# A change to a kernel

A Trainium2 kernel in Tile. Each change is traced through the code before it is run; then its result is given, and at the end why.

## The inputs

From the reference program:

~~~python
D_MODEL = 1024
BATCH = 1
SEQ = 128
DEPTH = 2
DEC_BATCH = 1
DEC_SEQ = 1024
PAST_LEN = 128
GRID_W = 64
N_EVEN = (DEPTH + 1) // 2
N_ODD = DEPTH // 2
EPS = 1e-6
H_A = 4
DH_A = D_MODEL // 8
W_A = H_A * DH_A
CHUNK_A = 128
FORGET_BIAS = 3.0
HQ_B = 8
HKV_B = 2
G_B = HQ_B // HKV_B
DH_B = D_MODEL // 16
W_B = HQ_B * DH_B
QBLOCK = 128
ROPE_THETA = 10000.0
H_C = 16
DH_C = D_MODEL // 16
W_C = H_C * DH_C
WIN_R_MAX = 8
WIN_C = 16
EVEN_SIZES = (W_A, W_A, W_A, W_A, 4 * H_A, W_B, HKV_B * DH_B, HKV_B * DH_B, W_A + W_B)
IN_EVEN = 4 * W_A + 4 * H_A + W_B + 2 * HKV_B * DH_B + W_A + W_B
IN_ODD = 4 * W_C
kernel_name = 'hybrid_mlstm_gqa_natten_diffusion_step'
_drawn_inputs = setup_inputs
def setup_inputs(seed: int = 0) -> dict:
    key = jax.random.key(seed)
    ks = jax.random.split(key, 32)
    nrm = lambda k, shape, s=1.0: s * jax.random.normal(k, shape, jnp.float32)
    gate_offset = jnp.tile(jnp.repeat(jnp.array([0.0, FORGET_BIAS], jnp.float32), H_A), 2)
    return {
        'x_prompt': nrm(ks[0], (BATCH, SEQ, D_MODEL)),
        'x_sample': nrm(ks[1], (DEC_BATCH, DEC_SEQ, D_MODEL)),
        'state_mlstm_C': nrm(ks[2], (DEC_BATCH, N_EVEN, 2, H_A, DH_A, DH_A), 0.1),
        'state_mlstm_n': nrm(ks[3], (DEC_BATCH, N_EVEN, 2, H_A, DH_A), 0.1),
        'state_mlstm_m': nrm(ks[4], (DEC_BATCH, N_EVEN, 2, H_A)),
        'cache_gqa_k': nrm(ks[5], (DEC_BATCH, N_EVEN, HKV_B, PAST_LEN, DH_B)),
        'cache_gqa_v': nrm(ks[6], (DEC_BATCH, N_EVEN, HKV_B, PAST_LEN, DH_B)),
        'cache_na_k': nrm(ks[7], (DEC_BATCH, N_ODD, H_C, PAST_LEN, DH_C)),
        'cache_na_v': nrm(ks[8], (DEC_BATCH, N_ODD, H_C, PAST_LEN, DH_C)),
        'c': nrm(ks[9], (DEC_BATCH, D_MODEL)),
        'c_ctx': nrm(ks[10], (D_MODEL,)),
        'w_mod': nrm(ks[11], (DEPTH, D_MODEL, 3 * D_MODEL), 0.5 * D_MODEL ** -0.5),
        'b_mod': nrm(ks[12], (DEPTH, 3 * D_MODEL), 0.01),
        'g_pre': 1.0 + nrm(ks[13], (DEPTH, D_MODEL), 0.05),
        'g_post': 1.0 + nrm(ks[14], (DEPTH, D_MODEL), 0.05),
        'w_in_ab': nrm(ks[15], (N_EVEN, D_MODEL, IN_EVEN), D_MODEL ** -0.5),
        'b_gates_ab': gate_offset + nrm(ks[16], (N_EVEN, 4 * H_A), 0.1),
        'g_hnorm_a': 1.0 + nrm(ks[17], (N_EVEN, W_A), 0.05),
        'g_qnorm_b': 1.0 + nrm(ks[18], (N_EVEN, DH_B), 0.05),
        'g_knorm_b': 1.0 + nrm(ks[19], (N_EVEN, DH_B), 0.05),
        'w_out_ab': nrm(ks[20], (N_EVEN, W_A + W_B, D_MODEL), (W_A + W_B) ** -0.5),
        'w_in_c': nrm(ks[21], (N_ODD, D_MODEL, IN_ODD), D_MODEL ** -0.5),
        'rpb_c': nrm(ks[22], (N_ODD, H_C, 2 * WIN_R_MAX - 1, 2 * WIN_C - 1), 0.1),
        'w_out_c': nrm(ks[23], (N_ODD, W_C, D_MODEL), W_C ** -0.5),
    }
def setup_inputs(seed=0):
    import zlib
    import numpy as np
    out = dict(_drawn_inputs(seed))
    spreads = {}
    factors = {'state_mlstm_C': 5.92,
     'state_mlstm_n': 21.922,
     'state_mlstm_m': 6.874,
     'cache_gqa_k': 8.0,
     'cache_gqa_v': 6.962,
     'g_post': 2.746,
     'g_hnorm_a': 4.561,
     'g_qnorm_b': 8.0,
     'rpb_c': 4.813}
    for name, (base, spread) in spreads.items():
        noise = np.random.default_rng([zlib.crc32(name.encode()), seed]).standard_normal(out[name].shape)
        drawn = base * np.exp(spread * noise) if base else spread * noise
        out[name] = __import__('jax').numpy.asarray(drawn.astype(out[name].dtype))
    for name, factor in factors.items():
        out[name] = (out[name] * factor).astype(out[name].dtype)
    return out
~~~

## The kernel

This version passes the check below. Parts that the changes do not touch are left out, as marked.

~~~python
from contextlib import ExitStack, contextmanager
import numpy as np
import concourse.bass as bass
import concourse.tile as tile
from concourse import mybir
from concourse._compat import with_exitstack
F32 = mybir.dt.float32
F32R = mybir.dt.float32r
AF = mybir.ActivationFunctionType
ALU = mybir.AluOpType
AX = mybir.AxisListType
PSUM = bass.MemoryType.PSUM
DRAM = bass.MemoryType.DRAM
P = 128
D = 1024
KB = D // P
T = 1152
NT = 9
NC = 3
CW = 384
HA = 4
DHB = 64
EPS = 1e-6
NEG = -1e30
NSLOT = 34
BANKS = {"pj": 2, "s": 3, "tr": 1, "ptr": 1, "o": 1}
TOKG = ((2576, 256, "kv"), (2064, 256, "q0"), (2320, 256, "q1"))
def chunk_order(d):
    return list(range(8)) if d == 0 else list(range(7, -1, -1))
class Kern:
    def __init__(self, ctx, tc, a, dbg):
        self.tc, self.nc, self.a, self.dbg = tc, tc.nc, a, dbg
        mk = lambda n, **k: ctx.enter_context(tc.tile_pool(name=n, bufs=1, **k))
        self.cp = mk("const")
        self.up = mk("slots")
        self.wp = mk("stage")
        self.sp = mk("small")
        self.dp = mk("scratch", space=DRAM)
        self.pp = mk("psum", space=PSUM)
        self.uid = 0
        self.flip = 0
        self.turn = self.turn5 = 0
    @contextmanager
    def phase(self, n, *tags):
        with self.tc.tile_pool(name=self.name(n), bufs=1, reuse_waits="tile") as tp:
            self.tp = tp
            for t in tags:
                self.t(*t)
            yield
    def name(self, n):
        self.uid += 1
        return f"{n}_{self.uid}"
    def u(self, shape, dt=F32, n="u"):
        return self.up.tile(shape, dt, tag="u", bufs=NSLOT, name=self.name(n))
    def ytile(self):
        return self.up.tile([P, T], F32, tag="y", bufs=1, name=self.name("y"))
    def st(self, shape, dt=F32, n="st"):
        return self.wp.tile(shape, dt, tag="st", bufs=3, name=self.name(n))
    def t(self, tag, bufs, shape, dt=F32):
        return self.tp.tile(shape, dt, tag=tag, bufs=bufs, name=self.name(tag))
    def sm(self, w, n="sm"):
        return self.sp.tile([P, w], F32, tag=f"sm{(w + 15) // 16}", bufs=16, name=self.name(n))
    def smg(self, w):
        return self.sp.tile([P, 4], F32, tag="smg", bufs=16, name=self.name("smg"))[:, :w]
    def const(self, shape, n, dt=F32):
        return self.cp.tile(shape, dt, tag=n, name=n)
    def ps(self, tag, dt=F32):
        return self.pp.tile([P, 512], dt, tag=tag, bufs=BANKS[tag], name=self.name(tag))
    def evac(self, out, in_):
        self.flip ^= 1
        if self.flip:
            self.nc.scalar.copy(out, in_)
        else:
            self.nc.vector.tensor_copy(out, in_)
    def flipped(self, out, in_):
        self.nc.tensor.transpose(out, in_, self.ident)
    def split(self, hi, lo, src, eng_hi=None, eng_lo=None):
        nc = self.nc
        if eng_hi is nc.vector:
            nc.vector.tensor_copy(hi, src)
        else:
            nc.scalar.copy(hi, src)
        (eng_lo or nc.gpsimd).tensor_tensor(lo, src, hi.bitcast(F32), ALU.subtract)
    def raw(self):
        return self.wp.tile([P, D], F32, tag="raw", bufs=2, name=self.name("raw"))
    def weights(self, src, vec=False, raw=None):
        nc = self.nc
        if raw is None:
            raw = self.raw()
            nc.sync.dma_start(raw, src)
        hi = self.u([P, D], F32R, "whi")
        lo = self.u([P, D], F32R, "wlo")
        self.split(hi, lo, raw, eng_hi=nc.vector if vec == "hi" else None, eng_lo=nc.vector if vec is True else None)
        return hi, lo
    def rstd(self, out, ss, n):
        nc = self.nc
        w = ss.shape[-1]
        nc.gpsimd.tensor_scalar(out, ss, 1.0 / n, EPS, ALU.mult, ALU.add)
        nc.gpsimd.tensor_tensor(out, out, self.mhalf[:, :w], ALU.pow)
    def setup(self):
# ... lines 101 to 125 left out
        self.csd = self.dp.tile([2 * KB, P], F32, name="csd")
# ... lines 127 to 132 left out
        self.x1d = self.dp.tile([T, D], F32, name="x1d")
        self.ggd = self.dp.tile([2, KB, 2, P], F32, name="ggd")
        self.rbd = self.dp.tile([2, NT, 8, P], F32, name="rbd")
        self.yd = self.dp.tile([8, P, T], F32, name="yd")
        self.gzd = self.dp.tile([4, P, T], F32, name="gzd")
    def mod_load(self, g):
        ws = []
        for q in range(4):
            wm = self.u([P, 2, 512], n="wm")
            self.nc.sync.dma_start(wm.rearrange("p a b -> p (a b)"), self.a["w_mod"][g, :, q * D : (q + 1) * D])
            ws.append(wm)
        return ws
    def mod_group(self, ws):
        nc = self.nc
        pm = self.ps("pj")
        for q, wm in enumerate(ws):
            for kk in range(2):
                k = 2 * q + kk
                b = 32 * (k % 4)
                nc.tensor.matmul(pm[b : b + 32, :], self.cT[:, k, :], wm[:, kk, :], start=k < 4, stop=k >= 4, tile_position=(0, b))
        acc = self.st([P, 512], n="acc")
        self.evac(acc, pm)
        return acc
    def mod_first(self, kind, g, ws):
        nc = self.nc
        m = (self.shift, self.scale)[kind][0]
        acc = self.mod_group(ws)
        p2 = self.ps("tr")
        for j in range(4):
            nc.tensor.matmul(p2[:, 2 * j : 2 * j + 2], acc[:, j * P : (j + 1) * P], self.sel, start=True, stop=True)
        nc.vector.tensor_copy(m[:, 4 * g : 4 * g + 4, :], p2[:, 0:8].rearrange("p (b r) -> p b r", r=2))
        self.mod_end(m, 0, kind, 4 * g, 4 * g + 4)
# ... lines 165 to 178 left out
    def mods_rest(self):
# ... lines 180 to 182 left out
        for hf in range(2):
            cb = self.t("cb", 1, [P, 2, 512])
            nc.sync.dma_start(cb.rearrange("p r (k f) -> p r k f", f=P), self.csd.rearrange("(o r k) f -> o r k f", o=1, r=2)[:, :, 4 * hf : 4 * hf + 4, :].to_broadcast([P, 2, 4, P]))
            for q in range(16):
                w = self.u([P, 2, 512], n="wm")
                nc.sync.dma_start(w.rearrange("p b k -> p (b k)"), a["w_modT"][hf, q])
                for b in range(2):
                    for r in range(2):
                        nc.vector.tensor_tensor_reduce(junk, w[:, b, :], cb[:, r, :], 1.0, 0.0, ALU.mult, ALU.add, mp[:, hf, q // 4, 2 * (q % 4) + b, r : r + 1])
                yield
        for j, (l, kind) in enumerate(((0, 2), (1, 0), (1, 1), (1, 2))):
            m = self.const([P, KB, 2], f"mod{l}{kind}")
            nc.vector.tensor_tensor(m, mp[:, 0, j], mp[:, 1, j], ALU.add)
            self.mod_end(m, l, kind)
            if kind < 2:
                (self.shift, self.scale)[kind][l] = m
    def chunk(self, n):
        return [(self.u([P, 3, CW], F32R, n + "h"), self.u([P, 3, CW], F32R, n + "l")) for _ in range(3)]
    def norm_in(self, xt, tmp, xn, eng=None):
        nc = self.nc
        ss = self.sm(1)
        nc.scalar.activation(tmp, xt, AF.Square, accum_out=ss)
        rs = self.sm(1)
        self.rstd(rs, ss, D)
        (eng or nc.vector).tensor_scalar(xn, xt, rs, 1.0, ALU.mult, ALU.mult)
    def norm_chunk(self, l, h, c, xn, ks, bank, pool=(1, 4, 6)):
        nc = self.nc
        sh, sc = self.shift[l], self.scale[l]
        for k in ks:
# ... lines 212 to 215 left out
            for r, s in ((0, slice(0, CW)),) if c < 2 else ((0, slice(0, 2 * P)), (1, slice(2 * P, CW))):
# ... lines 217 to 219 left out
                else:
                    nc.vector.tensor_scalar(full[:, s], pt[:, s], s1, s2, ALU.mult, ALU.add)
            hh, hl = self.act(h, k, c)
            self.split(hh, hl, full, eng_lo=nc.gpsimd if k in pool else nc.vector)
    def norm_out(self, l, h, i, xn, full):
        nc = self.nc
        r = 0 if i < 8 else 1
        sh, sc = self.shift[l], self.scale[l]
        for g in range(2):
            pt = self.ps(("tr", "ptr")[g])
            for j in range(4):
                k = 4 * g + j
                self.flipped(pt[:, j * P : (j + 1) * P], xn[:, k * P : (k + 1) * P])
            for j in range(4):
                k = 4 * g + j
                o, s1, s2 = pt[:, j * P : (j + 1) * P], sc[:, k, r : r + 1], sh[:, k, r : r + 1]
                if j % 2:
                    nc.scalar.activation(full[:, k, :], o, AF.Identity, scale=s1, bias=s2)
                else:
                    nc.vector.tensor_scalar(full[:, k, :], o, s1, s2, ALU.mult, ALU.add)
        o = (i % 3) * P
        for kt, (hh, hl) in enumerate(h[i // 3]):
            n = 3 if kt < 2 else 2
            f = full[:, 3 * kt : 3 * kt + n, :]
            self.split(hh[:, :n, o : o + P], hl[:, :n, o : o + P], f, eng_lo=(nc.gpsimd, nc.vector, nc.vector)[kt])
    def act(self, h, k, c, lo=0, hi=CW):
        hh, hl = h[c][k // 3]
        return hh[:, k % 3, lo:hi], hl[:, k % 3, lo:hi]
    def feat(self, h, w, evac, chunks=range(NC)):
        for c in chunks:
            ps = self.ps("pj")
            self.feat_part(ps, h, w, c, range(KB))
            evac(c, ps[:, :CW])
    def feat_part(self, ps, h, w, c, ks):
        nc = self.nc
        whi, wlo = w
        for k in ks:
            hh, hl = self.act(h, k, c)
            a, b = whi[:, k * P : (k + 1) * P], wlo[:, k * P : (k + 1) * P]
            nc.tensor.matmul(ps[:, :CW], a, hh, start=k == 0, stop=False)
            nc.tensor.matmul(ps[:, :CW], a, hl, start=False, stop=False)
            nc.tensor.matmul(ps[:, :CW], b, hh, start=False, stop=k == KB - 1)
    def tok(self, h, i, rhs, width):
        c, o = i // 3, (i % 3) * P
        return self.rows_by(lambda k: self.act(h, k, c, o, o + P), rhs, width)
    def rows_by(self, lhs, rhs, width):
        nc = self.nc
        ps = self.ps("pj")
        for k in range(KB):
            hh, hl = lhs(k)
            a, b = rhs(k)
            nc.tensor.matmul(ps[:, :width], hh, a, start=k == 0, stop=False)
            nc.tensor.matmul(ps[:, :width], hh, b, start=False, stop=False)
            nc.tensor.matmul(ps[:, :width], hl, a, start=False, stop=k == KB - 1)
        return ps[:, :width]
    def silu_gate(self, out, ps):
        nc = self.nc
        th = self.st([P, CW], n="th")
        nc.scalar.activation(th, ps, AF.Tanh, scale=0.5)
        nc.gpsimd.tensor_scalar(th, th, 0.5, 0.5, ALU.mult, ALU.add)
        nc.vector.tensor_tensor(out, th, ps, ALU.mult)
    def gates_proj(self, h):
        nc, a = self.nc, self.a
        raw = self.st([P, KB, 16], n="graw")
        nc.sync.dma_start(raw.rearrange("p a b -> p (a b)"), a["w_gate"])
        wg = self.u([P, KB, 64], F32R, "wg")
        nc.vector.memset(wg.bitcast(F32), 0.0)
        self.split(wg[:, :, 0:16], wg[:, :, 32:48], raw)
        gT = self.u([16, T], n="gT")
        def part(ps, c, ks):
            for k in ks:
                hh, hl = self.act(h, k, c)
                nc.tensor.matmul(ps[:64, :CW], wg[:, k, :], hh, start=k == 0, stop=False)
                nc.tensor.matmul(ps[:64, :CW], wg[:, k, :], hl, start=False, stop=k == KB - 1)
        def end(c, ps):
            cross = self.st([16, CW], n="cross")
            nc.scalar.copy(cross, ps[32:48, :CW])
            for o, x, y in self.rows(gT, c, ps[0:16, :CW], cross):
                nc.vector.tensor_tensor(o, x, y, ALU.add)
        return gT, part, end
    def gates(self, gT):
# ... lines 301 to 305 left out
        line = self.t("line", 1, [1, 5, 72])
# ... lines 307 to 324 left out
        for kind in range(2):
            pt = self.ps("tr")
            nc.tensor.transpose(pt[:72, :P], asm[:, kind].rearrange("p a b -> p (a b)"), self.ident)
            r = next(g72)
            nc.vector.tensor_scalar(r, pt[:72, :P], bg[:72, kind : kind + 1], None, ALU.add)
            rows.append(r)
        li, fg = rows
        lf = next(g72)
# ... lines 333 to 338 left out
        nc.vector.memset(cst, 1.0)
        nc.vector.tensor_tensor_scan(b, cst, lf, 0.0, ALU.mult, ALU.add)
        A, WK, F, M, W = (q5[:, j, :] for j in range(5))
        nc.vector.tensor_tensor(A, li, b, ALU.subtract)
# ... lines 343 to 357 left out
        for i in range(NT):
# ... lines 359 to 362 left out
            for s, order in dirs:
                c = order[i] if i < 8 else 8
                if i != 7:
                    o = minn[:, order[i + 1], s] if i < 7 else mout[:, c, s]
                    nc.vector.tensor_tensor(o, mout[:, c, s], bl[:, c, s], ALU.add)
        nc.sync.dma_start(a["out_m"], mout[:, 8, :])
        ast = line[:, 4]
        v1 = lambda t: t.rearrange("p c r -> p (c r)")
        nc.vector.tensor_tensor(ast, v1(minn), v1(amax), ALU.max)
        nc.vector.tensor_tensor(ast, v1(minn), ast, ALU.subtract)
# ... lines 373 to 384 left out
        nc.scalar.activation(W, M, AF.Exp, bias=mi[:72, 0:1], scale=-1.0)
        nc.scalar.activation(WK, A, AF.Exp, bias=mi[:72, 1:2])
        f = next(g72)
        nc.vector.tensor_tensor(f, b, M, ALU.add)
        nc.scalar.activation(F, f, AF.Exp, scale=-1.0)
        pt = self.ps("tr")
# ... lines 391 to 408 left out
    def states(self):
        nc, a = self.nc, self.a
        n0 = self.t("n0", 1, [8, P])
        nc.sync.dma_start(n0, a["n0"])
        pt = self.ps("tr")
        nc.tensor.transpose(pt[:, :8], n0, self.ident[:8, :8])
        self.n0T = self.const([P, 8], "n0T")
        nc.vector.tensor_copy(self.n0T, pt[:, :8])
    def by_cols(self, t):
        return t.rearrange("p (j r c) -> p j r c", r=16, c=8)
    def by_rows(self, t):
        return t.rearrange("p (r j c) -> p r j c", j=8, c=8)
    def rows(self, out, c, *ins):
        n = 3 if c < 2 else 2
        o = out[:, : 8 * P].rearrange("p (r j c) -> p j r c", j=8, c=8)[:, 3 * c : 3 * c + n]
        yield (o, *(self.by_cols(x[:, : n * P]) for x in ins))
        if c == 2:
            yield (out[:, 8 * P :], *(x[:, 2 * P :] for x in ins))
    def cols(self, t, ch):
        if ch == 8:
            return t[:, 8 * P :]
        return t[:, : 8 * P].rearrange("p (j r c) -> p r j c", j=8, r=16)[:, 2 * ch : 2 * ch + 2]
    def mlstm_proj(self, hd):
# ... lines 432 to 438 left out
        def tok3(src, dst):
            for g in range(NC):
                pt = self.ps("ptr")
                for i in range(3):
                    s = (3 * g + i) * P
                    self.flipped(pt[:, i * P : (i + 1) * P], src[:, s : s + P])
                self.evac(dst[:, 3 * g : 3 * g + 3, 0:P], pt[:, :CW].rearrange("p (a b) -> p a b", b=P))
        def qev(c, ps):
            for o, x in self.rows(qT, c, ps):
                self.evac(o, x)
        def kev(c, ps):
            for o, x in self.rows(kT, c, ps):
                nc.scalar.activation(o, x, AF.Copy, scale=float(P) ** -0.5)
            if c == 2:
                tok3(kT, k)
        def vev(c, ps):
            for o, x in self.rows(vT, c, ps):
                self.evac(o, x)
            if c == 2:
                nc.vector.memset(v[:, :, P], 1.0)
                tok3(vT, v)
        def oev(c, ps):
            g = gt[:, c * CW : (c + 1) * CW]
            nc.scalar.activation(g, ps, AF.Tanh, scale=0.5)
            nc.gpsimd.tensor_scalar(g, g, 1.0, self.ghn[:, hd : hd + 1], ALU.add, ALU.mult)
        def zev(c, ps):
            z = self.st([P, CW], n="z")
            self.silu_gate(z, ps)
            g = gt[:, c * CW : (c + 1) * CW]
            nc.vector.tensor_tensor(g, g, z, ALU.mult)
        return (qT, kT, k, v, gt), (qev, kev, vev, oev, zev)
    def mlstm(self, hd, qT, kT, k, v, gt):
        nc, a = self.nc, self.a
# ... lines 472 to 483 left out
        def update(chs):
            kw = self.t("kw", 2, [P, 2, P])
            for d in range(2):
                nc.gpsimd.tensor_tensor(kw[:, d, :], k[:, chs[d], :], nat[:, 1, chs[d], 4 * d + hd : 4 * d + hd + 1].to_broadcast([P, P]), ALU.mult)
            pu = self.ps("o")
            for d in range(2):
                nc.tensor.matmul(pu[:, d * P1 : (d + 1) * P1], kw[:, d, :], v[:, chs[d], :], start=True, stop=True)
            return [pu[:, d * P1 : (d + 1) * P1] for d in range(2)]
        for i in range(7):
            up = update([order[d][i] for d in range(2)])
            for d in range(2):
                ch, nx = order[d][i], order[d][i + 1]
                nc.vector.scalar_tensor_tensor(cs[d][:, nx, :], cs[d][:, ch, :], self.ast[:, ch, 4 * d + hd : 4 * d + hd + 1], up[d], ALU.mult, ALU.add)
        y = self.ytile()
        for g in range(NC):
            e = self.t("e", 3, [P, 2, CW])
            wb = self.t("e", 3, [P, 2, CW])
            for t, j in ((e, 0), (wb, 1)):
                for d in range(2):
                    src = self.rbd[j : j + 1, 3 * g : 3 * g + 3, 4 * d + hd, :]
                    nc.sync.dma_start(t[:, d, :].rearrange("p (c l) -> p c l", l=P), src.to_broadcast([P, 3, P]))
            for d in range(2):
                ev = e[:, d, :].rearrange("p (c l) -> p c l", l=P)
                av = nat[:, 0, 3 * g : 3 * g + 3, 4 * d + hd, None].to_broadcast([P, 3, P])
                nc.gpsimd.tensor_tensor(ev, av, ev, ALU.subtract)
                s = 1 if d == 0 else -1
# ... lines 510 to 512 left out
            ql = qT[:, g * CW : (g + 1) * CW]
            nc.vector.tensor_tensor(wb, wb, ql[:, None, :].to_broadcast([P, 2, CW]), ALU.mult)
            pst = self.ps("s")
            for i in range(3):
                s = (3 * g + i) * P
                nc.tensor.matmul(pst[:, i * P : (i + 1) * P], kT[:, s : s + P], qT[:, s : s + P], start=True, stop=True)
            nc.vector.tensor_tensor(e, e, pst[:, None, :CW].to_broadcast([P, 2, CW]), ALU.mult)
            po = [self.ps("s") for _ in range(2)]
            for i in range(3):
# ... lines 522 to 537 left out
            for d in range(2):
                pv = po[d][:, : 3 * P1].rearrange("p (c l) -> p c l", l=P1)
                nc.vector.tensor_tensor((hs, hb)[d], pv[:, :, 0:P], den[:, 3 * d : 3 * d + 3, None].to_broadcast([P, 3, P]), ALU.mult)
            nc.vector.tensor_tensor(hs, hs, hb, ALU.add)
            ss = self.sm(3)
            for i in range(3):
                nc.scalar.activation(hb[:, i, :], hs[:, i, :], AF.Square, accum_out=ss[:, i : i + 1])
            rs = self.sm(3)
            self.rstd(rs[:, :3], ss[:, :3], P)
            nc.gpsimd.tensor_tensor(hs, hs, rs[:, :3, None].to_broadcast([P, 3, P]), ALU.mult)
            pt = self.ps("tr")
            for i in range(3):
# ... lines 550 to 568 left out
    def gqa_tables(self):
        nc, a = self.nc, self.a
        self.rope = self.u([P, 2, NT, DHB], n="rope")
        nc.sync.dma_start(self.rope.rearrange("p a b c -> p (a b c)"), a["rope"])
        self.gqk = self.const([P, 2, DHB], "gqk")
        for j, nm in enumerate(("g_qn", "g_kn")):
            nc.sync.dma_start(self.gqk[:, j, :], a[nm].to_broadcast([P, DHB]))
        nc.vector.tensor_scalar(self.gqk[:, 0, :], self.gqk[:, 0, :], 0.125, None, ALU.mult)
    def norm_rope(self, ps, nh, j, i):
# ... lines 578 to 580 left out
        sq, x, t, t2 = (buf[:, q, :w] for q in range(4))
        hv = lambda x: x.rearrange("p (h d) -> p h d", d=DHB)
        nc.scalar.activation(sq, ps, AF.Square)
        nc.vector.tensor_tensor(hv(x), hv(ps), self.gqk[:, j, None, :].to_broadcast([P, nh, DHB]), ALU.mult)
        ss = self.sm(nh)
        nc.vector.reduce_sum(ss[:, :nh], hv(sq), axis=AX.X)
        rs = self.sm(nh)
        self.rstd(rs[:, :nh], ss[:, :nh], DHB)
        nc.vector.tensor_tensor(hv(t), hv(x), self.rope[:, 0, i, None, :].to_broadcast([P, nh, DHB]), ALU.mult)
        v5 = lambda x: x.rearrange("p (h x y z) -> p h x y z", x=2, y=2, z=16)
        sn = self.rope[:, 1, i, :].rearrange("p (x y z) -> p x y z", x=2, y=2)
        for hf in range(2):
            nc.vector.tensor_tensor(v5(t2)[:, :, :, hf, :], v5(x)[:, :, :, 1 - hf, :], sn[:, None, :, hf, :].to_broadcast([P, nh, 2, 16]), ALU.mult)
        nc.gpsimd.tensor_tensor(t, t, t2, ALU.add)
        nc.gpsimd.tensor_tensor(hv(t), hv(t), rs[:, :nh, None].to_broadcast([P, nh, DHB]), ALU.mult)
        return hv(t)
    def gqa_weights(self, g):
        a = self.a
        return [self.weights(a["w_tok"][g, :, q * D : (q + 1) * D], True) for q in range(2)]
    def key_stack(self, k, cols, bufs):
        nc = self.nc
        kd = self.t("kd", bufs, [P, 4, 2, DHB], F32R)
        hi = kd[:, 0:2, 0, :]
        nc.scalar.copy(hi, k)
        nc.gpsimd.tensor_tensor(kd[:, 2, :, :], k, hi.bitcast(F32), ALU.subtract)
        nc.vector.tensor_copy(kd[:, 0:2, 1, :], hi.bitcast(F32))
        pt = self.ps("ptr", F32R)
        for j in range(3):
            nc.tensor.transpose(pt[:, j * P : (j + 1) * P], kd[:, j].rearrange("p a b -> p (a b)"), self.identr)
        cols(pt[:, : 3 * P].bitcast(F32))
    def gqa_kv(self, h, w):
        nc, a = self.nc, self.a
        rhs = lambda k: tuple(x[:, (k % 4) * 256 : (k % 4 + 1) * 256] for x in w[k // 4])
        self.Kst = [self.u([P, T], F32R, n="Kst") for _ in range(3)]
        self.KstP = self.const([P, 3, P], "KstP", F32R)
# ... lines 616 to 631 left out
            def put(pt):
                if i == 8:
                    self.evac(self.KstP.rearrange("p a b -> p (a b)"), pt)
                else:
                    s = (8 if i == NT else i) * P
                    for j in range(3):
                        self.evac(self.Kst[j][:, s : s + P], pt[:, j * P : (j + 1) * P])
            self.key_stack(k, put, 3)
        return ahead
    def gqa_q(self, h, g, w, Qs, early):
        nc = self.nc
        ahead = None
        rhs = lambda k: tuple(x[:, (k % 4) * 256 : (k % 4 + 1) * 256] for x in w[k // 4])
        Q = []
        for i in range(NT):
            if i == NT - 4:
                ahead = self.gqa_weights(2) if g == 0 else self.gqa_gate(0)
            if i >= NT - 2 and g:
                q0 = Qs[0][0][:, i - NT + 2]
                early.append(self.gqa_scores([q0[:, hh] for hh in range(2)], 0, lambda s: self.u(s, n="pr")))
            ps = self.tok(h, i, rhs, 256)
            q = self.norm_rope(ps, 4, 0, i)
# ... lines 654 to 659 left out
            if i % 2 == 0:
                Q.append(self.u([P, 2, 4, P], F32R, n="Q"))
            self.evac(Q[-1][:, i % 2].rearrange("p a b -> p (a b)"), pt.bitcast(F32))
        return Q, ahead
    def zb(self, h):
        nc, a = self.nc, self.a
        for j in range(4):
            gz = self.u([P, T], n="gz")
            w = self.weights(a["w_ab"][20 + j], True)
            if j == 3:
                ahead = self.gqa_weights(0)
            self.feat(h, w, lambda c, ps: self.silu_gate(gz[:, c * CW : (c + 1) * CW], ps))
            nc.sync.dma_start(self.gzd[j], gz)
        return ahead
    def gqa_terms(self, q, kv, K, o=slice(None)):
        b = slice(kv * DHB, (kv + 1) * DHB)
        return (q, K[kv][:, o]), (q[b], K[2][b, o])
    def gqa_scores(self, Q, kv, new):
        nc = self.nc
        prs = []
        zero = self.zero[:, 0:1].to_broadcast([P, CW])
        for hh in range(2):
            pr = new([P, NC, CW])
            m3 = self.smg(3)
            for c in range(NC):
                s = self.ps(['s', 's', 's'][self.turn5 % 3])
                self.turn5 += 1
                for part, (x, y) in enumerate(self.gqa_terms(Q[hh], kv, self.Kst, slice(c * CW, (c + 1) * CW))):
                    nc.tensor.matmul(s[:, :CW], x, y, start=part == 0, stop=part == 1)
                nc.vector.tensor_tensor_reduce(pr[:, c, :], s[:, :CW], zero, -1.0, -NEG, ALU.add, ALU.min, m3[:, c : c + 1])
            nm = self.smg(1)
            nc.vector.tensor_reduce(nm, m3, AX.X, ALU.min)
# ... lines 692 to 694 left out
            for c in range(NC):
                nc.gpsimd.tensor_scalar(pr[:, c, :], pr[:, c, :], r, 1.0, ALU.mult, ALU.mult)
            prs.append(pr)
        return prs
    def gqa_apply(self, prs, V, po):
        nc = self.nc
        for c in range(NC):
            pts = []
            for hh in range(2):
# ... lines 704 to 710 left out
                else:
                    nc.scalar.copy(pt, tr[:, :CW])
                pts.append(pt)
            for m in range(3):
                kt = 3 * c + m
# ... lines 716 to 718 left out
    def gqa_gate(self, j):
        gz = self.u([P, T], n="gz")
        self.nc.sync.dma_start(gz, self.gzd[j])
        return gz
    def gqa_pair(self, Q, j, between, early, gz):
        nc = self.nc
        kv = j // 2
        V = lambda t: t[..., kv * DHB : (kv + 1) * DHB]
        y = self.ytile()
        for c in range(NC):
            po = self.ps("o")
            for t in range(3):
                i = 3 * c + t
                q = [Q[kv][i // 2][:, i % 2, 2 * (j % 2) + hh, :] for hh in range(2)]
                o = po[:, t * P : (t + 1) * P]
                if i < 8:
                    prs = early.pop(0) if early else self.gqa_scores(q, kv, lambda s: self.t("pr", 4, s))
                    self.gqa_apply(prs, V(self.V), o)
                    next(between, None)
                else:
                    self.ctx_unit([self.gqa_terms(x, kv, [self.KstP[:, j] for j in range(3)]) for x in q], [V(self.VP)] * 2, o, ("pt", 4, [P, CW]))
            self.put_y(4 + j, c, po, gz, y)
        return y
    def put_y(self, k, c, po, gz, y):
        nc = self.nc
        o = slice(c * CW, (c + 1) * CW)
        nc.vector.tensor_tensor(y[:, o], po[:, :CW], gz[:, o], ALU.mult)
        if k < KB - 1:
            nc.sync.dma_start(self.yd[k, :, o], y[:, o])
    def ctx_unit(self, S, V, po, tmp):
        nc = self.nc
        pr = self.t(*tmp)[:, : 2 * P].rearrange("p (h k) -> p h k", h=2)
        nm, s = self.sm(2), []
        for hh in range(2):
            s.append(self.ps("s")[:, :P])
            for part, (x, y) in enumerate(S[hh]):
                nc.tensor.matmul(s[hh], x, y, start=part == 0, stop=part == 1)
            nc.vector.reduce_max(nm[:, hh : hh + 1], s[hh], axis=AX.X, negate=True)
        r = self.sm(2)
        for hh in range(2):
            nc.scalar.activation(pr[:, hh, :], s[hh], AF.Exp, bias=nm[:, hh : hh + 1], accum_out=r[:, hh : hh + 1])
        nc.vector.reciprocal(r[:, :2], r[:, :2])
        nc.gpsimd.tensor_tensor(pr, pr, r[:, :2, None].to_broadcast([P, 2, P]), ALU.mult)
        tr = self.ps("tr")
        for hh in range(2):
            self.flipped(tr[:, hh * P : (hh + 1) * P], pr[:, hh, :])
        pt = self.t(*tmp)[:, : 2 * P]
        self.evac(pt, tr[:, : 2 * P])
        for hh in range(2):
            b = hh * DHB
            nc.tensor.matmul(po[b : b + DHB, :], V[hh], pt[:, hh * P : (hh + 1) * P], start=True, stop=True, tile_position=(0, b))
    def load_y(self, i, last=None, now=True):
        nc = self.nc
        n = KB - (last is not None)
        o = slice(i * P, (i + 1) * P)
        y = self.wp.tile([P, KB, P], F32, tag="raw", bufs=2, name=self.name("y"))
        nc.sync.dma_start(y[:, :n], self.yd[:n, :, o].rearrange("k p t -> p k t"))
        hi = self.u([P, KB, P], F32R, "yh")
        lo = self.u([P, KB, P], F32R, "yl")
        self.split(hi[:, :n], lo[:, :n], y[:, :n], eng_lo=(nc.gpsimd, nc.vector)[i % 2])
        if n < KB:
            self.late_y = lambda: self.split(hi[:, n], lo[:, n], last[:, o], nc.vector, nc.vector)
            if now:
                self.late_y()
        return hi, lo
    def w_out(self, l, j):
        return self.weights(self.a["w_out"][l, j], j % 2)
    def out_half(self, y, w, n, o, ss):
        nc = self.nc
        part = lambda x, k: x[:, (k % 2) * 512 : (k % 2 + 1) * 512]
        ps = self.rows_by(lambda k: (y[0][:, k], y[1][:, k]), lambda k: tuple(part(x, k) for x in w[4 * n + k // 2]), 512)
        oh = o[:, n * 512 : (n + 1) * 512]
        nc.scalar.activation(oh, ps, AF.Square, accum_out=ss[:, n : n + 1])
        nc.vector.tensor_copy(oh, ps)
    def out_end(self, o, ss, xt, out_ap):
        nc = self.nc
        rs = self.sm(1)
        nc.vector.tensor_tensor(rs, ss[:, 0:1], ss[:, 1:2], ALU.add)
        self.rstd(rs, rs, D)
        nc.vector.scalar_tensor_tensor(o, o, rs, self.gg, ALU.mult, ALU.mult)
        nc.vector.tensor_tensor(xt, xt, o, ALU.add)
        nc.sync.dma_start(out_ap, xt)
    def load_gg(self, l, r, gg):
        nc = self.nc
        self.gg = gg
        nc.sync.dma_start(self.gg, self.ggd[l : l + 1, :, r, :].to_broadcast([P, KB, P]))
        self.gg = self.gg.rearrange("p k f -> p (k f)")
    def na_proj(self, h, p):
        nc, a = self.nc, self.a
        W = lambda b: self.weights(a["w_c"][4 * p + b])
        two = lambda t: t[2 * p : 2 * p + 2].rearrange("h t d -> t h d")
        v2 = lambda t: t.rearrange("p (h d) -> p h d", d=DHB)
        vc = self.t("vc", 2, [P, P])
        nc.sync.dma_start(v2(vc), two(a["nv"]))
        kc = self.st([P, 2, DHB], n="kc")
        nc.sync.dma_start(kc, two(a["nk"]))
        kx = self.t("kx", 2, [P, 3, P], F32R)
        self.key_stack(kc, lambda pt: self.evac(kx.rearrange("p a b -> p (a b)"), pt), 1)
        gz = self.u([P, T], n="gz")
        zev = lambda c, ps: self.silu_gate(gz[:, c * CW : (c + 1) * CW], ps)
        if p < 7:
            self.feat(h, W(3), zev)
        v = self.u([P, NT, P], n="v")
        def vev(c, ps):
            vT = self.st([P, CW], n="vT")
            self.evac(vT, ps)
            pt = self.ps("ptr")
            for i in range(3):
                self.flipped(pt[:, i * P : (i + 1) * P], vT[:, i * P : (i + 1) * P])
            nc.vector.tensor_copy(v[:, 3 * c : 3 * c + 3, :].rearrange("p a b -> p (a b)"), pt[:, :CW])
        q = [self.u([P, T], F32R, n="q") for _ in range(2)]
        def qev(c, ps):
            o = slice(c * CW, (c + 1) * CW)
            for hh in range(2):
                b = hh * DHB
                hi, lo = q[hh][b : b + DHB, o], q[hh][DHB - b : 2 * DHB - b, o]
                nc.scalar.activation(hi, ps[b : b + DHB], AF.Copy, scale=0.125)
                nc.vector.scalar_tensor_tensor(lo, ps[b : b + DHB], 0.125, hi.bitcast(F32), ALU.mult, ALU.subtract)
        k = [self.u([P, T], F32R, n="k") for _ in range(2)]
        kl = self.u([P, T], F32R, n="kl")
        kp = self.st([P, P], n="kp")
        def kev(c, ps):
            o = slice(c * CW, (c + 1) * CW)
            for hh in range(2):
                b = slice(hh * DHB, hh * DHB + DHB)
                r = slice(DHB - hh * DHB, 2 * DHB - hh * DHB)
                nc.scalar.copy(k[hh][b, o], ps[b])
                nc.vector.tensor_tensor(kl[b, o], ps[b], k[hh][b, o].bitcast(F32), ALU.subtract)
                nc.sync.dma_start(k[hh][r, o].bitcast(F32), k[hh][b, o].bitcast(F32))
            if c == 2:
                nc.vector.tensor_copy(kp, ps[:, 256:])
                tr = self.ps("ptr")
                self.flipped(tr[:, :P], kp)
                ko = self.st([P, P], n="ko")
                nc.vector.tensor_copy(ko, tr[:, :P])
                nc.sync.dma_start(two(a["out_nk"]), v2(ko))
        self.feat(h, W(2), vev)
        nc.sync.dma_start(two(a["out_nv"]), v2(v[:, 8, :]))
        late = []
        if p < 7:
            self.feat(h, W(0), qev)
            self.feat(h, W(1), kev)
        else:
            self.feat(h, W(1), kev)
            wq, wz = W(0), W(3)
            late = [lambda w=w, e=e, c=c: self.feat(h, w, e, [c]) for c in range(NC) for w, e in ((wq, qev), (wz, zev))]
        def terms(hh, j, j0, j1):
            b = slice(hh * DHB, hh * DHB + DHB)
            qs, ks = slice(j * P, (j + 1) * P), slice(j0 * P, (j1 + 1) * P)
            return (q[hh][:, qs], k[hh][:, ks]), (q[hh][b, qs], kl[b, ks])
        return (q, terms, v, gz, kx, vc), late
    def na_pair(self, p, q, terms, v, gz, kx, vc):
        nc, a = self.nc, self.a
        bias = []
        for hh in range(2):
            b = self.u([P, T], n="bias")
            nc.sync.dma_start(b, a["na_bias"][2 * p + hh])
            bias.append(b)
        y = self.ytile()
        for c in range(NC):
            po = self.ps("o")
            for t in range(3):
                if t:
                    yield y
                j = 3 * c + t
                o = po[:, t * P : (t + 1) * P]
                if j < 8:
                    self.na_unit(q, terms, v, kx, vc, bias, j, o, p == 7)
                else:
                    self.ctx_unit([terms(hh, 8, 8, 8) for hh in range(2)], [v[:, 8, 0:DHB], v[:, 8, DHB:]], o, ("pt", 4, [P, 512]))
            self.put_y(p, c, po, gz, y)
            yield y
    def na_unit(self, q, terms, v, kx, vc, bias, j, po, alone):
        nc = self.nc
        j0, j1 = max(j - 1, 0), min(j + 1, 7)
        nl = (j1 - j0 + 1) * P
        n = nl + P
        lo, co, bo = (0, nl, 0) if j == 0 else (P, 0, 256 if j < 7 else 768)
        pts = []
        for hh in range(2):
            qs = q[hh][:, j * P : (j + 1) * P]
            s = self.ps("s")
# ... lines 901 to 906 left out
            nm = self.sm(1)
            nc.vector.tensor_tensor_reduce(x, s[:, :n], bias[hh][:, bo : bo + n], -1.0, -NEG, ALU.add, ALU.min, nm)
            r = self.sm(1)
            nc.scalar.activation(x, x, AF.Exp, bias=nm, scale=-1.0, accum_out=r)
# ... lines 911 to 916 left out
            self.evac(pt[:, :n], tr[:, :n])
            pts.append(pt)
        nk = n // P
        for i in range(nk):
# ... lines 921 to 924 left out
    def run(self):
        nc, a = self.nc, self.a
        x = lambda i: a["x_sample"][i * P : (i + 1) * P, :] if i < 8 else a["x_prompt"]
        W = lambda hd, b: self.weights(a["w_ab"][5 * hd + b])
        with self.phase("front"):
            self.setup()
            xs = []
            def load(i):
                xt = self.raw() if i in (4, 5) else self.u([P, D], n="x")
                nc.sync.dma_start(xt, x(i))
                xs.append(xt)
            def scale(i):
                self.norm_in(xs[i], self.t("x", 3, [P, D]), xs[i], nc.gpsimd if 3 <= i < 6 else None)
            def norm(c, ks, *banks):
                self.norm_chunk(0, h, c, xs[3 * c : 3 * c + 3], ks, lambda k: banks[k % len(banks)], (1, 4, 6) if c else (6,))
            for kind in range(2):
                (self.shift, self.scale)[kind][0] = self.const([P, KB, 2], f"mod0{kind}")
# ... lines 942 to 950 left out
            pr, evs = self.mlstm_proj(0)
            w = [W(0, 0), self.weights(a["w_ab"][1], "hi")]
            wm = [self.mod_load(g) for g in (1, 3)]
            raw = self.u([P, D], n="raw")
            nc.sync.dma_start(raw, a["w_ab"][2])
            norm(0, range(4), "ptr", "s", "s", "s")
            w.append(self.weights(None, raw=raw))
            acc = [self.ps("o")] + [self.ps("s") for _ in range(3)]
            part = [gpart] + [lambda ps, c, ks, w=w: self.feat_part(ps, h, w, c, ks) for w in w]
            for b in range(4):
                part[b](acc[b], 0, range(4))
# ... lines 962 to 971 left out
            for c in range(NC):
                for b in range(4):
                    ps = self.ps("pj") if c else acc[b]
                    part[b](ps, c, range(0 if c else 4, KB))
                    (evs[b - 1] if b else gend)(c, ps[:, :CW])
                    if c == 1 and b == 0:
                        norm(2, range(KB), "tr", "ptr")
        rest = iter(())
        def blocks(hd, evs, bs):
            for b in bs:
                w = W(hd, b)
                for c in range(NC):
                    self.feat(h, w, evs[b], [c])
                    next(rest, None)
        with self.phase("a"):
            self.gates(gT)
            self.states()
            blocks(0, evs, (3, 4))
            nxt, evs = self.mlstm_proj(1)
            blocks(1, evs, (0, 1))
        with self.phase("mlstm", ("c0", 1, [P, 2, P]), ("e", 3, [P, 2, CW])):
            rest = self.mods_rest()
            for hd in range(HA):
                self.mlstm(hd, *pr)
                if hd < HA - 1:
                    pr = nxt
                    blocks(hd + 1, evs, (2, 3, 4))
                    if hd < HA - 2:
                        nxt, evs = self.mlstm_proj(hd + 2)
                        blocks(hd + 2, evs, (0, 1))
            for _ in rest:
                pass
            self.gqa_tables()
        with self.phase("g", ("nr", 3, [P, 4, 256]), ("kd", 3, [P, 2, 2, 2, DHB], F32R)):
            w = self.gqa_kv(h, self.zb(h))
            Q, early = [], []
            for g in range(2):
                q, w = self.gqa_q(h, g, w, Q, early)
                Q.append(q)
        gz, w = w, []
        with self.phase("gqa"):
            ahead = (w.append(self.w_out(0, k)) for k in range(KB))
            for j in range(4):
                last = self.gqa_pair(Q, j, ahead if j >= 2 else iter(()), early, gz)
                gz = self.gqa_gate(j + 1) if j < 3 else None
        h = []
        with self.phase("out0"):
            new = lambda: self.t("x", 5, [P, D])
            ys = [self.load_y(i, last) for i in range(2)]
            for c in range(NC):
                tiles = range(3 * c, 3 * c + 3)
                if c < 2:
                    h.append(self.chunk("h"))
                else:
                    os = [(new(), self.sm(2)) for _ in tiles]
                    for i in tiles:
                        if i + 2 < NT:
                            ys.append(self.load_y(i + 2, last))
                        self.out_half(ys[i], w, 0, *os[i % 3])
                    h.append(self.chunk("h"))
                for i in tiles:
                    if i in (0, 8):
                        self.load_gg(0, i // 8, self.t("gg", 1, [P, KB, P]))
                    if c < 2:
                        ys.append(self.load_y(i + 2, last))
                    xt = new()
                    nc.sync.dma_start(xt, x(i))
                    o, ss = (new(), self.sm(2)) if c < 2 else os[i % 3]
                    for n in range(c // 2, 2):
                        self.out_half(ys[i], w, n, o, ss)
                    self.out_end(o, ss, xt, self.x1d[i * P : (i + 1) * P, :])
                    self.norm_in(xt, o, o)
                    self.norm_out(1, h, i, o, xt.rearrange("p (k t) -> p k t", t=P))
        with self.phase("na"):
            for p in range(8):
                tiles, late = self.na_proj(h, p)
                unit = self.na_pair(p, *tiles)
                if p < 7:
                    for _ in unit:
                        pass
            w, ys = [], []
            def out(i):
                if i in (0, 8):
                    self.load_gg(1, i // 8, self.u([P, KB, P], n="gg"))
                if i + 1 < NT:
                    ys.append(self.load_y(i + 1, last))
                xt = self.u([P, D], n="x")
                nc.sync.dma_start(xt, self.x1d[i * P : (i + 1) * P, :])
                o, ss = self.u([P, D], n="o"), self.sm(2)
                for n in range(2):
                    self.out_half(ys[i], w, n, o, ss)
                self.out_end(o, ss, xt, a["out_ys"][i * P : (i + 1) * P, :] if i < 8 else a["out_yp"])
            late[0]()
            late[1]()
            for j, last in enumerate(unit):
                for f in late[2 * j + 2 : 2 * j + 4]:
                    f()
                for k in range(3 * j, min(3 * j + 3, KB)):
                    w.append(self.w_out(1, k))
                if j == 0:
                    ys = [self.load_y(0, last, False)]
                if j == 2:
                    self.late_y()
                if j in (4, 6):
                    out(j // 2 - 2)
            for i in range(2, NT):
                out(i)
@with_exitstack
def tile_kernel(ctx: ExitStack, tc: tile.TileContext, dbg=None, **a):
    Kern(ctx, tc, a, dbg).run()
def _by_cols(t):
    return np.ascontiguousarray(t.reshape(16, 8, 8, -1).transpose(1, 0, 2, 3)).reshape(t.shape)
def _by_rows(t):
    return np.ascontiguousarray(t.reshape(8, 16, 8, -1).transpose(1, 0, 2, 3)).reshape(t.shape)
def _rope_tables():
    f32 = np.float32
    t = _by_cols(np.arange(1024))
    row, col = (t // 64).astype(f32), (t % 64).astype(f32)
    q = DHB // 4
    freqs = (f32(10000.0) ** (-np.arange(q, dtype=f32) / f32(q))).astype(f32)
    ar, ac = row[:, None] * freqs, col[:, None] * freqs
    cos = np.concatenate([np.cos(ar), np.cos(ar), np.cos(ac), np.cos(ac)], 1)
    sin = np.concatenate([-np.sin(ar), np.sin(ar), -np.sin(ac), np.sin(ac)], 1)
    cos = np.concatenate([cos, np.ones((P, DHB))], 0)
    sin = np.concatenate([sin, np.zeros((P, DHB))], 0)
    tab = np.stack([cos, sin]).astype(f32).reshape(2, NT, P, DHB)
    return np.ascontiguousarray(tab.transpose(2, 0, 1, 3).reshape(P, 2 * NT * DHB))
def _consts():
    c = np.zeros((P, 258), np.float32)
    c[:, :P] = np.eye(P)
    c[:, P : 2 * P] = np.eye(P)[::-1]
    for p in range(P):
        if p % 32 < 2:
            c[p, 2 * P + p % 32] = 1.0
    return c
def _bias_index():
    WR, WC, R, G = 8, 16, 16, 64
    def part(j, j0, j1):
        q = np.arange(P)
        qr, qc = q // 8, 8 * j + q % 8
        kk = np.arange((j1 - j0 + 1) * P)
        kr, kc = (kk % P) // 8, 8 * (j0 + kk // P) + kk % 8
        rs = np.clip(qr - WR // 2, 0, R - WR)[:, None]
        cs = np.clip(qc - WC // 2, 0, G - WC)[:, None]
        ok = (kr >= rs) & (kr < rs + WR) & (kc >= cs) & (kc < cs + WC)
        ix = (kr[None] - qr[:, None] + WR - 1) * (2 * WC - 1) + kc[None] - qc[:, None] + WC - 1
        return np.where(ok, ix, -1)
    zero = np.full((P, P), -2)
    return np.concatenate([part(0, 0, 1), zero, part(3, 2, 4), zero, part(7, 6, 7)], 1)
def _blocks(w, cols, width=P):
    return np.stack([w[:, c : c + width].reshape(KB, P, width).transpose(1, 0, 2).reshape(P, KB * width) for c in cols])
def layout(i):
# ... lines 1124 to 1135 left out
    a["b_gates"] = np.tile(g["b_gates_ab"].reshape(2, 2, 4).transpose(0, 2, 1).reshape(8, 2), (NT, 1))
# ... lines 1137 to 1146 left out
    a["w_out"] = wo.transpose(0, 4, 1, 3, 2, 5).reshape(2, KB, P, D)
    a["w_c"] = _blocks(g["w_in_c"][0], [b * D + p * P for p in range(8) for b in range(4)])
    ix = _bias_index()
    rpb = g["rpb_c"][0].reshape(16, -1)
# ... lines 1151 to 1154 left out
OUTS = {
# ... lines 1156 to 1165 left out
SHAPES = [(1, P, D), (1, 1024, D), (1, 1, 2, 4, P, P), (1, 1, 2, 4, P), (1, 1, 2, 4), (1, 1, 2, P, DHB), (1, 1, 2, P, DHB), (1, 1, 16, P, DHB), (1, 1, 16, P, DHB)]
def finish(o):
    o = [np.asarray(x) for x in o]
    o[1] = _by_rows(o[1])
    return tuple(x.reshape(s) for x, s in zip(o, SHAPES))
def kernel(**inputs):
# ... lines 1172 to 1175 left out
    for n, v in layout(inputs).items():
        arrays[f"in_{n}_dram"] = v
        args[n] = nc.dram_tensor(f"in_{n}_dram", v.shape, F32, kind="ExternalInput").ap()
    for i, (n, shape) in enumerate(OUTS.items()):
        args[n] = nc.dram_tensor(f"out_{i}_dram", shape, F32, kind="ExternalOutput").ap()
# ... lines 1181 to 1185 left out
~~~

## The check

Each version is built for the chip and then run in the instruction-level simulator with its race detector on. The run must end, and the outputs must be finite and agree with the reference within bounds. A version can fail by a data race, a semaphore race, a deadlock, NaN or inf, wrong values, a read of memory that it has not written, or a refusal by the build. The simulator fills memory that was never written with NaN and refuses most reads of bytes that still belong to an earlier tile. Tile gives a tile its slot at its first write; tiles of one tag take their slots in the order in which the code first writes them, while other ready work may be reordered; a deadlock over slots is found when the kernel is built.

## Change 1, to the kernel above

~~~diff
--- before.py
+++ after.py
@@ -783,29 +783,30 @@
         return hi, lo
     def w_out(self, l, j):
         return self.weights(self.a["w_out"][l, j], j % 2)
-    def out_half(self, y, w, n, o, ss):
+    def out_half(self, y, w, n, o, ss, gg):
         nc = self.nc
         part = lambda x, k: x[:, (k % 2) * 512 : (k % 2 + 1) * 512]
         ps = self.rows_by(lambda k: (y[0][:, k], y[1][:, k]), lambda k: tuple(part(x, k) for x in w[4 * n + k // 2]), 512)
         oh = o[:, n * 512 : (n + 1) * 512]
         nc.scalar.activation(oh, ps, AF.Square, accum_out=ss[:, n : n + 1])
-        nc.vector.tensor_copy(oh, ps)
+        nc.vector.tensor_tensor(oh, ps, gg[:, n * 512 : (n + 1) * 512], ALU.mult)
     def out_end(self, o, ss, xt, out_ap):
         nc = self.nc
         rs = self.sm(1)
         nc.vector.tensor_tensor(rs, ss[:, 0:1], ss[:, 1:2], ALU.add)
         self.rstd(rs, rs, D)
-        nc.vector.scalar_tensor_tensor(o, o, rs, self.gg, ALU.mult, ALU.mult)
-        nc.vector.tensor_tensor(xt, xt, o, ALU.add)
+        nc.vector.scalar_tensor_tensor(xt, o, rs, xt, ALU.mult, ALU.add)
         nc.sync.dma_start(out_ap, xt)
     def load_gg(self, l, r, gg):
-        nc = self.nc
-        self.gg = gg
-        nc.sync.dma_start(self.gg, self.ggd[l : l + 1, :, r, :].to_broadcast([P, KB, P]))
-        self.gg = self.gg.rearrange("p k f -> p (k f)")
-    def na_proj(self, h, p):
+        self.nc.sync.dma_start(gg.rearrange("p (k f) -> p k f", f=P), self.ggd[l : l + 1, :, r, :].to_broadcast([P, KB, P]))
+        return gg
+    def na_weights(self, p, b, raw=None):
+        if raw is not None:
+            self.nc.sync.dma_start(raw, self.a["w_c"][4 * p + b])
+        return self.weights(self.a["w_c"][4 * p + b], raw=raw)
+    def na_proj(self, h, p, w):
         nc, a = self.nc, self.a
-        W = lambda b: self.weights(a["w_c"][4 * p + b])
+        W = lambda b: self.na_weights(p, b)
         two = lambda t: t[2 * p : 2 * p + 2].rearrange("h t d -> t h d")
         v2 = lambda t: t.rearrange("p (h d) -> p h d", d=DHB)
         vc = self.t("vc", 2, [P, P])
@@ -817,7 +818,7 @@
         gz = self.u([P, T], n="gz")
         zev = lambda c, ps: self.silu_gate(gz[:, c * CW : (c + 1) * CW], ps)
         if p < 7:
-            self.feat(h, W(3), zev)
+            self.feat(h, w[0] or W(3), zev)
         v = self.u([P, NT, P], n="v")
         def vev(c, ps):
             vT = self.st([P, CW], n="vT")
@@ -852,7 +853,7 @@
                 ko = self.st([P, P], n="ko")
                 nc.vector.tensor_copy(ko, tr[:, :P])
                 nc.sync.dma_start(two(a["out_nk"]), v2(ko))
-        self.feat(h, W(2), vev)
+        self.feat(h, w[1] or W(2), vev)
         nc.sync.dma_start(two(a["out_nv"]), v2(v[:, 8, :]))
         late = []
         if p < 7:
@@ -1014,6 +1015,7 @@
             for j in range(4):
                 last = self.gqa_pair(Q, j, ahead if j >= 2 else iter(()), early, gz)
                 gz = self.gqa_gate(j + 1) if j < 3 else None
+        gg = [self.load_gg(0, 0, self.raw())]
         h = []
         with self.phase("out0"):
             new = lambda: self.t("x", 5, [P, D])
@@ -1027,39 +1029,40 @@
                     for i in tiles:
                         if i + 2 < NT:
                             ys.append(self.load_y(i + 2, last))
-                        self.out_half(ys[i], w, 0, *os[i % 3])
+                            gg.append(self.load_gg(0, 1, self.raw()))
+                        self.out_half(ys[i], w, 0, *os[i % 3], gg[i // 8])
+                    first = [self.na_weights(0, 3, new())]
                     h.append(self.chunk("h"))
                 for i in tiles:
-                    if i in (0, 8):
-                        self.load_gg(0, i // 8, self.t("gg", 1, [P, KB, P]))
                     if c < 2:
                         ys.append(self.load_y(i + 2, last))
                     xt = new()
                     nc.sync.dma_start(xt, x(i))
                     o, ss = (new(), self.sm(2)) if c < 2 else os[i % 3]
                     for n in range(c // 2, 2):
-                        self.out_half(ys[i], w, n, o, ss)
+                        self.out_half(ys[i], w, n, o, ss, gg[i // 8])
                     self.out_end(o, ss, xt, self.x1d[i * P : (i + 1) * P, :])
                     self.norm_in(xt, o, o)
                     self.norm_out(1, h, i, o, xt.rearrange("p (k t) -> p k t", t=P))
+        first.append(self.na_weights(0, 2))
         with self.phase("na"):
             for p in range(8):
-                tiles, late = self.na_proj(h, p)
+                tiles, late = self.na_proj(h, p, (None, None) if p else first)
                 unit = self.na_pair(p, *tiles)
                 if p < 7:
                     for _ in unit:
                         pass
-            w, ys = [], []
+            w, ys, gg = [], [], []
             def out(i):
-                if i in (0, 8):
-                    self.load_gg(1, i // 8, self.u([P, KB, P], n="gg"))
+                if i in (0, 6):
+                    gg.append(self.load_gg(1, i // 6, self.u([P, D], n="gg")))
                 if i + 1 < NT:
                     ys.append(self.load_y(i + 1, last))
                 xt = self.u([P, D], n="x")
                 nc.sync.dma_start(xt, self.x1d[i * P : (i + 1) * P, :])
                 o, ss = self.u([P, D], n="o"), self.sm(2)
                 for n in range(2):
-                    self.out_half(ys[i], w, n, o, ss)
+                    self.out_half(ys[i], w, n, o, ss, gg[i // 8])
                 self.out_end(o, ss, xt, a["out_ys"][i * P : (i + 1) * P, :] if i < 8 else a["out_yp"])
             late[0]()
             late[1]()
~~~

### Trace

1. The diff, in order.
- `out_half` gains `gg`. Its PSUM evacuation changes from a Vector copy to a Vector multiply by a half of `gg`.
- `out_end` merges two Vector instructions into one that writes `xt` in place.
- `load_gg` fills a [P, D] tile from `ggd` and returns it. `self.gg` disappears.
- `na_weights` is new. `na_proj` takes `w`, and its z and v blocks use `w[0]` and `w[1]` when given.
- Layer 0: `gg[0]` is a `raw` tile (tag "raw", 2 slots) loaded before "out0", and `gg[1]` is another at i = 6. The phase tag "gg" goes.
- `first` holds two weight pairs (tag "u", 34 slots). One is staged in a tag "x" tile (5 slots), the other in "raw".
- Final `out`: `gg` tiles of tag "u" are loaded at i = 0 and i = 6.

2. Arithmetic of `out_half`. Does the sum of squares now include the gate? `nc.scalar.activation(oh, ps, AF.Square, accum_out=...)` still reads `ps`, and the multiply then overwrites `oh`. So `ss` stays ungated. Before: (o·rs)·gg + xt. Now: (ps·gg)·rs + xt, the same up to rounding. The halves n = 0 and 1 select `gg` columns 0:512 and 512:1024, matching `oh`. The multiply has one PSUM input and one SBUF input, which the Trainium skill allows for VectorE (at most one tensor input from PSUM), with an fp32 output in SBUF.

3. `scalar_tensor_tensor(xt, o, rs, xt, ALU.mult, ALU.add)`: could in-place output harm its input? The PSUM-free operands `o` and `xt` are two streams with one [P, 1] scalar. Output and second input are the same addresses in the same order, so each element is read before its own result is written; the split-half mode is for a single tensor source only. Later, `norm_in(xt, o, o)` uses `o` as scratch, whose old value is no longer needed. Tile orders the read of `rs` after the Pool `rstd`.

4. `load_gg`. `gg.rearrange("p (k f) -> p k f", f=P)` on [128, 1024] gives [128, 8, 128], equal to the broadcast source. The row is k-major, as the old flattening was. The full tile is written before any read. `mod_end`, which presumably fills `ggd`, is left out, but `ggd` is a tracked DRAM tile and the new load still follows `for _ in rest` in code order. The only printed reader of `self.gg` was `out_end`, now rewritten.

5. "raw" slots. `gg[0]` holds one of 2 slots from before `load_y(0)` until `out_half` of i = 7, n = 1. Does strict rotation make `load_y(1)` wait on it for ever? Slots come from a free pool: tag "u" already keeps `w` and `h` resident while `ys` tiles pass by. So y0, y1, y2 and so on use the other slot in turn, each freed by its split. A split covers `y[:, :7]`; the eighth block comes from `last`.
- The eight `w_out` stages precede `gg[0]`: `ahead` is advanced 8 times in j = 2, so all are written earlier.
- At i = 6, `load_y(8)` takes the free slot, its split frees it, and `gg[1]` takes it. No further raw tile is needed before i = 7 finishes with `gg[0]`.
- `na_weights(0, 2)` after the loop takes `gg[0]`'s slot. No earlier instruction waits on it.

6. Is `gg[1]` present for tile 8? In the c = 2 half-0 loop, `i + 2 < NT` is true only at i = 6, so the append happens exactly once. `gg[i // 8]` is `gg[0]` for i = 0..7 and `gg[1]` for i = 8, in both halves.

7. "u" slots in "out0". `w` has 8 pairs = 16. Each `h` chunk has 3 pairs = 6. Each `ys` entry is 2.
- i = 0: 16 + 6 (ys 0–2) + 6 (h0) = 28.
- i = 3: ys 3, 4, 5 are 6, w 16, h0 6, h1 6 = 34 at most. At i = 4, y6 waits for ys3, whose matmuls are already behind it.
- i = 6: h0 and h1 12, w 16, ys 6, 7, 8 = 34.
- The new pair whi, wlo comes before h2 in first-write order. It waits for w[0..3], released by half 0 of tile 8: 34 − 8 = 26, +2 = 28, +6 for h2 = 34. This fits, even with ys 6 still counted.
Can half 0 of tile 8 depend on that pair? It needs ys8, w[0..3], `os[2]`, `gg[1]` and a "pj" bank, all written ahead of it. No cycle. After the phase the second pair uses slots freed by ys or w[4..7].

8. "x" slots, 5. Tile 5 leaves xt5 and o5; os6, os7, os8 fill the other three. The staging tile takes the first one freed by tile 5, and xt6 the next. `xt7` waits for the staging tile, os6 or xt6. The staging tile is freed by its split, which waits for w[0..3] as in step 7, not for any xt. Peak with one xt: 3 + 1 + 1 = 5. Its DMA is placed by `na_weights` before `weights(..., raw=raw)`, which skips its own load, so no unwritten byte is read. Its split is issued inside the phase, and a later pool's tile on the staging tile's bytes waits for it.

9. Neighbours on the engines. The staging split is an ACT copy and a Pool subtract, behind y8's split and tile 5's `rstd`. Their wait is for PE work whose evacuations precede them in code. Nothing loops back.

10. `na_proj`. For p = 0, `first[0]` is block 3 and `first[1]` is block 2; the code uses them for `zev` and `vev`, previously W(3) and W(2). A tuple is truthy, and `(None, None)` falls back to `W` for p = 1..7. The comprehension's `w` is its own name. At p = 0 the residents are h 18 plus 4 weights = 22, leaving 12 for gz, v and the rest, while the first pairs free as used.

11. Final `out`. `i // 6` gives region 0 at i = 0 and 1 at i = 6, and `gg[i // 8]` picks region 1 only for tile 8. At j = 4: pair 7's q, k, kl, v, gz (7), bias 2, w 16, ys0 and ys1 4, gg, xt, o 3 = 32. `h` is finished after `late[5]` at j = 1. At i = 6 the attention tiles are gone: w 16, two gg, two ys pairs and a few rows, well below 34. `gg = []` is bound before `out` runs.

12. Space: "out0" loses its 4096-byte gg tag, and no tag gains a slot. Both `raw` users are 4096 bytes per partition.

13. Weighing. No step leaves a fault. The riskiest access is the long-held `gg[0]` in the two-slot "raw" tag, with the exactly full 34 "u" slots at the prefetch beside it. The former closes because the y tiles pass through the other slot one by one; the latter because `w[4 * n + k // 2]` with n = 0 ends the use of w[0..3] before h2 is written. The forecast is a pass, with slot deadlock as the residual risk.

Verdict before the run: it passes the check (chance of passing: 88 in 100).

### Result

The version passed the check.

## Why change 1 passed

A near version deadlocked:

~~~text
DeadlockException: Deadlock detected!
Tile y_1894_9663 (needed by I-9664, InstDMACopy from kernel.py::775) is waiting for a slot of tag 'raw' of pool 'stage' (bufs=2); all of that tag's slots are held by raw_1789_9010, raw_1893_9661.
If the tiles on a line above must be live at the same time, raise bufs= for their tag or give some of them another tag.
  line 1184, in kernel: with tile.TileContext(nc, schedule_with_timeline_sim=True) as tc:
~~~

From that version to this one:

~~~diff
--- before.py
+++ after.py
@@ -1027,8 +1027,8 @@
                 else:
                     os = [(new(), self.sm(2)) for _ in tiles]
-                    gg.append(self.load_gg(0, 1, self.raw()))
                     for i in tiles:
                         if i + 2 < NT:
                             ys.append(self.load_y(i + 2, last))
+                            gg.append(self.load_gg(0, 1, self.raw()))
                         self.out_half(ys[i], w, 0, *os[i % 3], gg[i // 8])
                     first = [self.na_weights(0, 3, new())]
~~~

The place most likely to break is the tag "raw" with its two slots. `gg[0]` keeps one from before "out0" until `out_half` of tile 7 with n = 1. All y tiles from 0 to 8 must pass through the other.

The deciding line order is `ys.append(self.load_y(i + 2, last))`, then `gg.append(self.load_gg(0, 1, self.raw()))`. At i = 6, tile 8's y is written and read by its split. That split frees the slot for `gg[1]`, which is held until tile 8's second half.

The near version filled `gg[1]` before the loop. The message shows this: y_1894_9663 waits while raw_1789_9010 and raw_1893_9661 hold both slots. By their order these are likely `gg[0]` and `gg[1]`. `gg[1]` waits for tile 8, which needs that y. `gg[0]` waits for tile 7's second half. Its "pj" bank is first written after the one for tile 8's first half, and its matmuls stand behind those on TensorE. Tile 8's first half needs the same y, so the cycle closes.

The rule comes from the stated slot rule and the message: tiles of one tag are first written in code order, and a slot returns only after its holder's last access.

The trace in hindsight. The forecast was right. Step 5 decided it: `load_y(8)` "takes the free slot, its split frees it, and `gg[1]` takes it". Steps 7 and 8 closed the other slot risks. Their counts hold on recount as upper bounds: 28, 34, 26 + 2 + 6 = 34, and five "x" tiles.

Step 4 is false in "The only printed reader of `self.gg` was `out_end`". The old `load_gg` also read it, in `self.gg = self.gg.rearrange(...)`. Both readers are rewritten, so nothing follows from the error. Step 4 also rests on a guess about the left-out `mod_end`, "presumably fills `ggd`".

The pass settles the residual doubt about slot deadlock and the values in the simulator. It settles nothing about the chip.

To carry over. When a change parks a long-lived tile in a small staging tag, find its last reader and check that every transient tile needed before that reader can still pass. Place a second long-lived tile after the last such transient in code order.
